# A change to a kernel

A Trainium2 kernel in raw Bass. Each change is traced through the code before it is run; then its result is given, and at the end why.

## The inputs

From the reference program:

~~~python
D_MODEL = 1024
BATCH = 1
SEQ = 256
DEPTH = 1
D_PLE = 256
D_ATTN = D_MODEL // 2
HEAD_DIM = 64
N_ATTN_HEADS = D_ATTN // HEAD_DIM
D_POOL = D_MODEL - D_ATTN
POOL_WINDOWS = (2, 4, 8, 16)
N_POOL_GROUPS = len(POOL_WINDOWS)
POOL_GROUP_DIM = D_POOL // N_POOL_GROUPS
D_MIX = D_ATTN + D_POOL
D_IN_PROJ = 3 * D_ATTN + D_POOL
MOBA_BLOCK = 256
MOBA_TOPK = 3
Q_CHUNK = 64
REL_BUCKETS = 32
REL_MAX_DIST = 128
N_EXPERT_GROUPS = 4
EXPERTS_PER_GROUP = 8
D_EXPERT = 512
TOP_K_INNER = 2
RMS_EPS = 1e-6
kernel_name = "hymba_moba_pool_hiermoe_block"
_drawn_inputs = setup_inputs
def setup_inputs(seed: int = 0) -> dict:
    key = jax.random.key(seed)
    ks = jax.random.split(key, 24)
    f32 = jnp.float32
    nrm = lambda k, shape, s: jax.random.normal(k, shape, f32) * s
    L, G, E = DEPTH, N_EXPERT_GROUPS, EXPERTS_PER_GROUP
    return {
        "x": nrm(ks[0], (BATCH, SEQ, D_MODEL), 1.0),
        "p": nrm(ks[1], (DEPTH, BATCH, SEQ, D_PLE), 1.0),
        "g_mix": 1.0 + nrm(ks[2], (L, D_MODEL), 0.05),
        "w_in": nrm(ks[3], (L, D_MODEL, D_IN_PROJ), D_MODEL ** -0.5),
        "w_pool": nrm(ks[4], (L, N_POOL_GROUPS, POOL_GROUP_DIM, POOL_GROUP_DIM), POOL_GROUP_DIM ** -0.5),
        "pool_scale": 1.0 + nrm(ks[5], (L, D_POOL), 0.1),
        "w_out": nrm(ks[6], (L, D_MIX, D_MODEL), D_MIX ** -0.5),
        "rel_bias": nrm(ks[7], (REL_BUCKETS, N_ATTN_HEADS), 0.5),
        "g_ffn": 1.0 + nrm(ks[8], (L, D_MODEL), 0.05),
        "w_r1": nrm(ks[9], (L, D_MODEL, G), D_MODEL ** -0.5),
        "b_r1": nrm(ks[10], (L, G), 0.01),
        "w_r2": nrm(ks[11], (L, G, D_MODEL, E), D_MODEL ** -0.5),
        "b_r2": nrm(ks[12], (L, G, E), 0.01),
        "w_gate": nrm(ks[13], (L, G, E, D_MODEL, D_EXPERT), D_MODEL ** -0.5),
        "w_up": nrm(ks[14], (L, G, E, D_MODEL, D_EXPERT), D_MODEL ** -0.5),
        "w_down": nrm(ks[15], (L, G, E, D_EXPERT, D_MODEL), D_EXPERT ** -0.5),
        "g_ple": 1.0 + nrm(ks[16], (L, D_MODEL), 0.05),
        "w_ple_proj": nrm(ks[17], (L, D_PLE, D_MODEL), D_PLE ** -0.5),
        "w_ple_gate": nrm(ks[18], (L, D_MODEL, D_MODEL), D_MODEL ** -0.5),
        "g_final": 1.0 + nrm(ks[19], (D_MODEL,), 0.05),
    }
def setup_inputs(seed=0):
    import zlib
    import numpy as np
    out = dict(_drawn_inputs(seed))
    spreads = {}
    factors = {'b_r1': 8.0, 'b_r2': 3.13, 'g_ple': 7.163}
    for name, (base, spread) in spreads.items():
        noise = np.random.default_rng([zlib.crc32(name.encode()), seed]).standard_normal(out[name].shape)
        drawn = base * np.exp(spread * noise) if base else spread * noise
        out[name] = __import__('jax').numpy.asarray(drawn.astype(out[name].dtype))
    for name, factor in factors.items():
        out[name] = (out[name] * factor).astype(out[name].dtype)
    return out
~~~

## The kernel

This version passes the check below. Parts that the changes do not touch are left out, as marked.

~~~python
from contextlib import ExitStack
import numpy as np
import concourse.bass as bass
from concourse import mybir
F32 = mybir.dt.float32
I32 = mybir.dt.int32
ALU = mybir.AluOpType
ACT = mybir.ActivationFunctionType
AX = mybir.AxisListType.X
P = 128
SEQ = 256
TILES = SEQ // P
D = 1024
HEADS, HEAD_DIM = 8, 64
D_ATTN = HEADS * HEAD_DIM
GROUPS, GROUP_EXPERTS, D_EXPERT = 4, 8, 512
EXPERTS = GROUPS * GROUP_EXPERTS
QUAD = 4
SLOTS = 32
QUADS_PER_STEP = 2
STEPS = EXPERTS // QUAD // QUADS_PER_STEP
PASSES = SEQ // SLOTS
D_PLE = 256
POOL_WINDOWS = (2, 4, 8, 16)
POOL_GROUPS = len(POOL_WINDOWS)
PAD = 16
BUCKETS, MAX_DIST = 32, 128
EPS = 1e-6
MASKED = -1e30
RING = 8
UNIT = 4096
W_IN_UNITS, W_OUT_UNITS, QUAD_UNITS = 4, 2, 12
EARLY = (2, 3, 4)
FIRST_EXPERT_UNIT = W_IN_UNITS + W_OUT_UNITS - len(EARLY)
STEP_UNITS = QUADS_PER_STEP * QUAD_UNITS
STEP_USES = STEP_UNITS // RING
EXPERT_UNITS = STEPS * STEP_UNITS
BIAS_ROW = 384
NO_SLOT = 1000.0
PLE_BANKS = ((4, 5), (6, 4))
C_IDENT, C_FLIP, C_EARLIER, C_ONES, C_SLOT, C_FIRST, C_EDGE = 0, 128, 256, 384, 512, 544, 576
C_KEPT = C_EDGE + POOL_GROUPS * PAD
def layer_kernel(nc, a, out):
    with ExitStack() as ctx:
        def sbuf(name, cols, dt=F32, rows=P):
            return ctx.enter_context(nc.sbuf_tensor(name, [rows, cols], dt))
        def sem(name):
            return ctx.enter_context(nc.semaphore(name))
        ring = ctx.enter_context(nc.sbuf_tensor("ring", [P, RING, UNIT], F32))
        x_sb = ctx.enter_context(nc.sbuf_tensor("x_sb", [P, TILES, D], F32))
        h_sb = ctx.enter_context(nc.sbuf_tensor("h_sb", [P, TILES, D], F32))
        hT = ctx.enter_context(nc.sbuf_tensor("hT", [P, 8, SEQ], F32))
# ... lines 53 to 57 left out
        gains = ctx.enter_context(nc.sbuf_tensor("gains", [P, 3, 8], F32))
        g_final = sbuf("g_final_sb", D)
        consts = sbuf("consts", C_KEPT)
        w_pool = ctx.enter_context(nc.sbuf_tensor("w_pool_sb", [P, POOL_GROUPS, P], F32))
        pool_scale = sbuf("pool_scale_sb", POOL_GROUPS)
        router = ctx.enter_context(nc.sbuf_tensor("router", [P, 8, GROUPS + EXPERTS], F32))
# ... lines 64 to 67 left out
        sum_sq = sbuf("sum_sq", 16)
        base = sbuf("base", 8)
        root = sbuf("root", 8)
        rstd = sbuf("rstd", 8)
        row_max = ctx.enter_context(nc.sbuf_tensor("row_max", [P, HEADS, TILES], F32))
        neg_max = ctx.enter_context(nc.sbuf_tensor("neg_max", [P, HEADS, TILES], F32))
        row_sum = ctx.enter_context(nc.sbuf_tensor("row_sum", [P, TILES, HEADS], F32))
        row_inv = ctx.enter_context(nc.sbuf_tensor("row_inv", [P, TILES, HEADS], F32))
        routing = sbuf("routing", 12 * TILES * EXPERTS)
        tiny = ctx.enter_context(nc.sbuf_tensor("tiny", [P, 16, TILES], F32))
        ranks = ctx.enter_context(nc.sbuf_tensor("ranks", [P, TILES, EXPERTS], F32))
# ... lines 79 to 82 left out
        earlier = consts[:, C_EARLIER:C_EARLIER + P]
# ... lines 84 to 101 left out
        ple = [v_area[:, :], hT[:, 0:4, :].rearrange("p c t -> p (c t)")]
# ... lines 103 to 123 left out
        scratch = attn_area[:, 0:1024]
        pT = attn_area[:, 1536:2048].rearrange("p (c t) -> p c t", c=2)
        p_sb = h_sb[:, 0, 512:1024].rearrange("p (t n) -> p t n", t=TILES)
        gateT = bias_area[:, :].rearrange("p (c t) -> p c t", c=8)
        mixT = hT
        psum = ctx.enter_context(nc.psum_tensor("psum", [P, 8, 512], F32))
        bias_dram = nc.dram_tensor("bias_by_distance", [HEADS, BIAS_ROW], F32, kind="Internal").ap()
# ... lines 131 to 140 left out
        squared, squared_vec, based, rooted, inverted, normed = map(
            sem, ("squared", "squared_vec", "based", "rooted", "inverted", "normed"))
# ... lines 143 to 151 left out
            sem, ("scores_ps", "scored", "exped", "probs_ps", "probs_sb"))
        attn_ps, attn_sb, attnT_ps, attnT_sb, mix_ps = map(
            sem, ("attn_ps", "attn_sb", "attnT_ps", "attnT_sb", "mix_ps"))
        logitsT_ps, logitsT_sb, logits_ps, exp_in, exp_out, chosen, rank_ps, routed = map(
            sem, ("logitsT_ps", "logitsT_sb", "logits_ps", "exp_in", "exp_out", "chosen", "rank_ps", "routed"))
        pT_ps, pT_sb, ple_ps, ple_sb = map(sem, ("pT_ps", "pT_sb", "ple_ps", "ple_sb"))
        open_ps, opened, final_x, final_out = map(
            sem, ("gate_logits_ps", "gate_opened", "final_x", "final_out"))
        names = ("selected", "sel_ready", "gath_ps", "xT_act", "xT_vec", "scat_ps", "scat_sb", "gate_ps", "silu_ready", "up_ps",
                 "hid_ready", "hidT_ps", "hidT_sb", "down_ps", "down_act", "down_vec", "scattered")
        early_in_0, early_in_1, early_in_2, early_in_3 = (sem(f"early_unit_in{i}") for i in range(4))
        x_added, copied_act = sem("x_added"), sem("copied_act")
        main_s = {n: sem("m_" + n) for n in names}
        more_s = {n: sem("o_" + n) for n in names}
# ... lines 166 to 175 left out
        p_dram = a["p"][0, 0].rearrange("(t p) n -> p t n", p=P)
        def ring_position(u, first_quad):
            return FIRST_EXPERT_UNIT + u + (len(EARLY) if first_quad and u < EARLY[0] else 0)
        def load_early(queue, which, experts, arrived):
            kind, part = divmod(EARLY[which], 4)
            for e in experts:
                places = early_place[which][e]
                n = 1024 // len(places)
                for i, place in enumerate(places):
                    queue.dma_start(place, (w_gate, w_up)[kind][0, part][:, e, n * i:n * i + n]).then_inc(arrived, 16)
        def broadcast(row):
            return row.rearrange("(o n) -> o n", o=1).broadcast_to([P, row.shape[0]])
        def unit(slot):
            return ring[:, slot, :]
        def expert_unit(slot):
            return unit(slot).rearrange("p (e n) -> p e n", e=QUAD)
        def squares(which, t):
            return 4 * which + 2 * t - (2 if which else 0)
        def half_of(v, t, half):
            return v[:, t, 512 * half:512 * half + 512]
        block = ctx.enter_context(nc.Block())
        @block.sync
        def _(sp):
            for t in range(TILES):
                sp.dma_start(x_sb[:, t, :], x_dram[t]).then_inc(x_in[t], 16)
            sp.dma_start(ident, a["consts"][:, 0:P]).then_inc(ident_in, 16)
            with nc.allow_non_contiguous_dma(reason="512 pairs of values"):
# ... lines 203 to 205 left out
            def load_w_in(i):
                sp.dma_start(unit(i), w_in[i]).then_inc(slot_in[i], 16)
# ... lines 208 to 227 left out
            for i in range(W_OUT_UNITS):
                s = W_IN_UNITS + i
                sp.dma_start(unit(s).rearrange("p (c n) -> p c n", c=4), w_out[1 - i]).then_inc(slot_in[s], 16)
            def load_step(step, quad0, arrived, free, base, units=range(STEP_UNITS), first_quad=False):
                for u in units:
                    q, i = divmod(u, QUAD_UNITS)
                    kind, part = divmod(i, 4)
                    w = (w_gate, w_up, w_down)[kind]
                    position = ring_position(u, first_quad)
                    sp.wait_ge(free, step * STEP_UNITS + position - base + 1)
                    sp.dma_start(expert_unit(position % RING), w[bass.ds(quad0 + q, 1), part][0]
                                 ).then_inc(arrived[position % RING], 16)
            in_ring = [u for u in range(STEP_UNITS) if u not in EARLY]
            load_step(0, 0, slot_in, ring_free, 0, in_ring[:RING], True)
            sp.wait_ge(ple_ps, 2 * TILES)
            sp.wait_ge(squared, squares(1, 1) + 2)
            load_early(sp, 1, range(QUAD), early_in_1)
            sp.wait_ge(x_added, 4)
            load_early(sp, 2, (0, 1), early_in_3)
            load_step(0, 0, slot_in, ring_free, 0, in_ring[RING:], True)
            with sp.Fori(1, STEPS) as step:
                load_step(step, step * QUADS_PER_STEP, slot_in, ring_free, 0)
            sp.wait_ge(routed, 1)
            with sp.If(sp.value_load(most_int[0:1, 0:1], min_val=0, max_val=SEQ) > SLOTS):
                sp.wait_ge(ring_free, RING + FIRST_EXPERT_UNIT + EXPERT_UNITS)
# ... lines 253 to 258 left out
                n = FIRST_EXPERT_UNIT + EXPERT_UNITS + i
                sp.wait_ge(ring_free, n + 1)
                sp.dma_start(unit(n % RING).rearrange("p (i n) -> p i n", i=2), w_ple_gate[i]
                             ).then_inc(slot_in[n % RING], 16)
            for t in range(TILES):
                for half in range(2):
                    sp.wait_ge(final_out, 2 * t + half + 1)
                    sp.dma_start(out_dram[t][:, 512 * half:512 * half + 512], half_of(h_sb, t, half)
                                 ).then_inc(out_done, 16)
            sp.wait_ge(out_done, 16 * 2 * TILES)
        @block.scalar
        def _(act):
            warmed = [0]
            def load_table(func):
                i = warmed[0]
                warmed[0] += 1
                act.activation(warm[:, i:i + 1], eps[:, 0:1], func)
            def square(which, t, half, source, ready, at):
                act.wait_ge(ready, at)
                n = squares(which, t) + half
                if n:
                    act.wait_ge(squared, n)
                column = 4 * which + 2 * t + half
                act.activation(scratch[:, 512 * half:512 * half + 512], source, ACT.Square,
                               accum_out=sum_sq[:, column:column + 1]).then_inc(squared, 1)
            def root_of(which, t):
                c = 2 * which + t
                if (which, t) == (0, 1):
                    act.wait_ge(squared_vec, 1)
                    part = eps[:, 0:1]
                else:
                    act.wait_ge(squared, squares(which, t) + 2)
                    act.wait_ge(based, max(c, 1))
                    part = base[:, c:c + 1]
                act.activation(root[:, c:c + 1], sum_sq[:, 2 * c + 1:2 * c + 2], ACT.Sqrt, scale=1.0 / D,
                               bias=part).then_inc(rooted, 1)
            def by_gain(which, dest, bank):
                for c in range(4):
                    last = act.activation(dest[:, c, :], psum[:, bank, P * c:P * c + P], ACT.Copy,
                                          scale=gains[:, which, c:c + 1])
                return last
            def turned_out(which, t, bank, dest):
                act.wait_ge(turned_ps, 4 * which + 2 * t + 1)
                by_gain(which, dest[:, 0:4, t * P:(t + 1) * P], bank).then_inc(turned_act, 1)
            act.wait_ge(vec, 1)
            load_table(ACT.Sqrt)
            for half in range(2):
                square(0, 0, half, half_of(x_sb, 0, half), x_in[0], 16)
            for t in range(TILES):
                root_of(0, t)
            act.wait_ge(inverted, 2)
            act.activation(h_sb[:, 1, :], x_sb[:, 1, :], ACT.Copy, scale=rstd[:, 1:2]).then_inc(scaled[1], 1)
            act.wait_ge(gains_in, 16)
            for t in range(TILES):
# ... lines 313 to 322 left out
            def exponents(h):
                act.wait_ge(scored, h + 1)
                if h >= 2:
                    act.wait_ge(probs_ps, h - 1)
                for t in range(TILES):
                    lo, hi = (0, 128) if t == 0 else (128, 384)
                    act.activation(probs[h % 2][:, lo:hi], scores[h % 2][:, lo:hi], ACT.Exp,
                                   bias=neg_max[:, h, t:t + 1], accum_out=row_sum[:, t, h:h + 1]).then_inc(exped, 1)
            def head_pair_out(pair):
                act.wait_ge(attnT_ps, pair + 1)
                act.copy(mixT[:, pair, :], psum[:, 7, 256:512]).then_inc(attnT_sb, 1)
# ... lines 334 to 351 left out
            def ple_out(t, half):
                act.wait_ge(ple_ps, 2 * t + half + 1)
                act.copy(ple[t][:, 512 * half:512 * half + 512], psum[:, PLE_BANKS[t][half], :]).then_inc(ple_sb, 1)
            act.wait_ge(later_gains_in, 32)
            for t in range(TILES):
# ... lines 357 to 363 left out
            for t in range(TILES):
                act.wait_ge(turned_ps, 4 + 2 * t + 2)
                act.wait_ge(inverted, 2 + t + 1)
                act.activation(h_sb[:, t, :], h_sb[:, t, :], ACT.Copy, scale=rstd[:, 2 + t:3 + t]).then_inc(normed, 1)
            ple_out(0, 0)
            ple_out(0, 1)
# ... lines 370 to 376 left out
            def moe_step(step, s):
                for q in range(QUADS_PER_STEP):
                    n = step * QUADS_PER_STEP + q
                    act.wait_ge(s["gath_ps"], n * 2 + 1)
                    by_gain(1, xT[:, 0:4, :], 6).then_inc(s["xT_act"], 1)
                    act.wait_ge(s["gate_ps"], n + 1)
                    act.activation(silu, psum[:, 4, :], ACT.Silu).then_inc(s["silu_ready"], 1)
                    act.wait_ge(s["hidT_ps"], n + 1)
                    act.copy(hiddenT[:, :, :], psum[:, 4, :].rearrange("p (c s) -> p c s", c=4)
                             ).then_inc(s["hidT_sb"], 1)
                    act.wait_ge(s["down_ps"], n + 1)
                    act.copy(down_sb[:, 0:512], psum[:, 6, :]).then_inc(s["down_act"], 1)
# ... lines 389 to 391 left out
            with act.If(act.value_load(most_int[0:1, 0:1], min_val=0, max_val=SEQ) > SLOTS):
                with act.Fori(0, PASSES - 1) as again:
                    with act.Fori(0, STEPS) as step:
                        moe_step(again * STEPS + step, more_s)
                act.wait_ge(more_s["scattered"], (PASSES - 1) * 2 * EXPERTS // QUAD)
                act.nop()
            load_table(ACT.Sqrt)
            for t in range(TILES):
                act.wait_ge(main_s["scattered"], 2 * EXPERTS // QUAD - 1 + t)
                act.copy(half_of(x_sb, t, 1), psum[:, 2 * t + 1, :]).then_inc(copied_act, 1)
            for t in range(TILES):
                turned_out(2, t, 4 + 2 * t, gateT)
            for t in range(TILES):
                for half in range(2):
                    square(2, t, half, half_of(x_sb, t, half), *((summed, 4 + t + 1), (copied_act, t + 1))[half])
                root_of(2, t)
            load_table(ACT.Sigmoid)
            for t in range(TILES):
                for half in range(2):
                    n = 2 * t + half
                    act.wait_ge(open_ps, n + 1)
                    act.wait_ge(inverted, 4 + t + 1)
                    act.activation(half_of(h_sb, t, half), psum[:, n, :], ACT.Sigmoid, scale=rstd[:, 4 + t:5 + t]
                                   ).then_inc(opened, 1)
                    if half:
                        load_table(ACT.Sqrt)
                    square(3, t, half, half_of(x_sb, t, half), final_x, n + 1)
                root_of(3, t)
                if t == 0:
                    load_table(ACT.Sigmoid)
        @block.gpsimd
        def _(pool):
            pool.memset(pool_area[:, 0:3 * width].rearrange("p (g t) -> p g t", g=3 * POOL_GROUPS)[:, :, 0:PAD], 0.0
                        ).then_inc(padded, 1)
            pool.wait_ge(bias_row_ready, 2)
            pool.dma_start(bias_dram[:, :], bias_row).then_inc(bias_out, 16)
            pool.wait_ge(bias_out, 16)
            skewed = bass.AP(tensor=bias_dram.tensor, offset=0, ap=[[1, P], [BIAS_ROW, HEADS], [1, SEQ]])
            pool.dma_start(bias_of, skewed).then_inc(bias_in, 16)
            pool.dma_start(p_sb, p_dram).then_inc(p_in, 16)
            pool.wait_ge(route_in, 16 * (3 + GROUPS))
            pool.tensor_copy(router[:, :, 0:GROUPS], r1_sb.rearrange("p i c g -> p (i c) g")
                             ).then_inc(router_ready, 1)
            for g in range(GROUPS):
                lo = GROUPS + g * GROUP_EXPERTS
                pool.tensor_copy(router[:, :, lo:lo + GROUP_EXPERTS],
                                 r2_sb[:, g, :, :].rearrange("p i (c e) -> p (i c) e", c=2)).then_inc(router_ready, 1)
            pool.wait_ge(consts_in, 16)
            pool.wait_ge(padded, 1)
            pool.wait_ge(z_act, 2)
            source, dest, n = u_pad, sum_a, 0
            for stage, w in enumerate(POOL_WINDOWS):
                half = w // 2
                pool.tensor_tensor(dest[:, stage:, PAD:], source[:, stage:, PAD:],
                                   source[:, stage:, PAD - half:PAD + SEQ - half], ALU.add).then_inc(pool_step, 1)
                n += 1
                pool.wait_ge(pool_step, n)
                sums = dest[:, stage, PAD:]
                pool.tensor_scalar(sums[:, PAD:], sums[:, PAD:], 1.0 / w, None, ALU.mult).then_inc(pool_step, 1)
                pool.tensor_tensor(sums[:, 0:PAD], sums[:, 0:PAD], edge[:, stage, :], ALU.mult).then_inc(pool_step, 1)
                n += 2
                pool.wait_ge(pool_step, n)
                pool.tensor_tensor(sums, sums, u_pad[:, stage, PAD:], ALU.subtract).then_inc(pooled, 1)
                source, dest = dest, (sum_b if dest is sum_a else sum_a)
            pool.wait_ge(pool_ps, POOL_GROUPS)
            load_early(pool, 0, (0, 1), early_in_0)
            pool.wait_ge(scored, HEADS)
            load_early(pool, 0, (2, 3), early_in_0)
            pool.dma_start(w_ple_sb, w_ple).then_inc(w_ple_in, 16)
            load_early(pool, 2, (2, 3), early_in_2)
            pool.wait_ge(main_s["scattered"], 2)
            pool.dma_start(g_final[:, :], broadcast(a["g_final"])).then_inc(tail_in, 16)
        @block.vector
        def _(dve):
            steps = [0]
            def done(ins):
                steps[0] += 1
                ins.then_inc(vec, 1)
                dve.wait_ge(vec, steps[0])
            dve.memset(filler, 0.0).then_inc(filler_ready, 1)
            done(dve.memset(eps[:, :], EPS))
            dve.memset(bias_row[:, SEQ:BIAS_ROW], MASKED).then_inc(bias_row_ready, 1)
            def base_of(which, t):
                c = 2 * which + t
                dve.wait_ge(squared, squares(which, t) + 1)
                dve.tensor_scalar(base[:, c:c + 1], sum_sq[:, 2 * c:2 * c + 1], 1.0 / D, EPS, ALU.mult, ALU.add
                                  ).then_inc(based, 1)
            def invert(which, t):
                c = 2 * which + t
                dve.wait_ge(rooted, c + 1)
                dve.reciprocal(rstd[:, c:c + 1], root[:, c:c + 1]).then_inc(inverted, 1)
                dve.wait_ge(inverted, c + 1)
                return rstd[:, c:c + 1]
            def by_gain(which, dest, bank):
                return dve.tensor_tensor(dest, psum[:, bank, :].rearrange("p (c s) -> p c s", c=4),
                                         gains[:, which, 4:8].unsqueeze(2).broadcast_to([P, 4, P]), ALU.mult)
            def turned_out(which, t, bank, dest):
                dve.wait_ge(turned_ps, 4 * which + 2 * t + 2)
                by_gain(which, dest[:, 4:8, t * P:(t + 1) * P], bank).then_inc(turned_vec, 1)
# ... lines 491 to 511 left out
            def biased(h):
                dve.wait_ge(scores_ps, h + 1)
                if h >= 2:
                    dve.wait_ge(exped, 2 * (h - 1))
                for t in range(TILES):
                    lo, hi = (0, 128) if t == 0 else (128, 384)
                    done(dve.tensor_tensor_reduce(scores[h % 2][:, lo:hi], psum[:, 4 + h % 2, lo:hi],
                                                  bias_of[:, h, 256 - (hi - lo):256], 1.0, 3 * MASKED, ALU.add,
                                                  ALU.max, row_max[:, h, t:t + 1]))
                dve.tensor_scalar(neg_max[:, h, :], row_max[:, h, :], -1.0, None, ALU.mult).then_inc(scored, 1)
# ... lines 522 to 558 left out
            def row(i):
                return small[:, i, :, :]
            def spread(v, n):
                return v.unsqueeze(2).broadcast_to([P, TILES, n])
# ... lines 563 to 573 left out
            def one_hot(values, n, top, dest, scratch, inverse=False):
                done(dve.tensor_reduce(top, values, AX, ALU.max))
                done(dve.tensor_tensor(dest, values, spread(top, n), ALU.is_equal))
                done(dve.tensor_tensor(dest, dest, first[:, 0:n].unsqueeze(1).broadcast_to([P, TILES, n]), ALU.mult))
                done(dve.tensor_reduce(scratch, dest, AX, ALU.max))
                done(dve.tensor_tensor(dest, dest, spread(scratch, n), ALU.not_equal if inverse else ALU.is_equal))
# ... lines 580 to 615 left out
            done(dve.tensor_reduce(most, psum[:, 7, 64:96], AX, ALU.max))
            def moe_step(step, quad0, s, moved_on=None, first_quad=False):
                if moved_on is not None:
                    dve.wait_ge(next_ranks, moved_on)
                for q in range(QUADS_PER_STEP):
                    n = step * QUADS_PER_STEP + q
                    e0 = (quad0 + q) * QUAD
                    def of_quad(v):
                        return v[:, :, bass.ds(e0, QUAD)].unsqueeze(3).broadcast_to([P, TILES, QUAD, SLOTS])
# ... lines 625 to 628 left out
                    if first_quad and q == 0:
                        work_out_gates()
                    dve.tensor_tensor(weighted, select, of_quad(gates), ALU.mult).then_inc(s["sel_ready"], 1)
                    dve.wait_ge(s["gath_ps"], n * 2 + 2)
                    by_gain(1, xT[:, 4:8, :], 7).then_inc(s["xT_vec"], 1)
# ... lines 634 to 636 left out
                    dve.wait_ge(s["up_ps"], n + 1)
                    dve.tensor_tensor(hidden, silu, psum[:, 5, :], ALU.mult).then_inc(s["hid_ready"], 1)
                    dve.wait_ge(s["down_ps"], n + 1)
                    dve.tensor_copy(down_sb[:, 512:1024], psum[:, 7, :]).then_inc(s["down_vec"], 1)
# ... lines 641 to 644 left out
            with dve.If(dve.value_load(most_int[0:1, 0:1], min_val=0, max_val=SEQ) > SLOTS):
                with dve.Fori(0, PASSES - 1) as again:
                    dve.tensor_scalar(ranks[:, :, :], ranks[:, :, :], float(-SLOTS), None, ALU.add
                                      ).then_inc(next_ranks, 1)
                    with dve.Fori(0, STEPS) as step:
                        moe_step(again * STEPS + step, step * QUADS_PER_STEP, more_s, again + 1)
                dve.wait_ge(more_s["scattered"], (PASSES - 1) * 2 * EXPERTS // QUAD)
                dve.nop()
            for t in range(TILES):
                dve.wait_ge(main_s["scattered"], 2 * EXPERTS // QUAD - 1 + t)
                dve.tensor_copy(half_of(x_sb, t, 0), psum[:, 2 * t, :]).then_inc(summed, 1)
            for t in range(TILES):
                turned_out(2, t, 5 + 2 * t, gateT)
            for t in range(TILES):
                base_of(2, t)
            for t in range(TILES):
                invert(2, t)
            dve.wait_ge(tail_in, 16)
            dve.wait_ge(ple_sb, 2 * TILES)
            for t in range(TILES):
                for half in range(2):
                    n = 2 * t + half
                    gate, x_half = half_of(h_sb, t, half), half_of(x_sb, t, half)
                    dve.wait_ge(opened, n + 1)
                    done(dve.tensor_tensor(gate, gate, ple[t][:, 512 * half:512 * half + 512], ALU.mult))
                    dve.tensor_tensor(x_half, x_half, gate, ALU.add).then_inc(final_x, 1)
                    if half == 0:
                        base_of(3, t)
                scale = invert(3, t)
                for half in range(2):
                    dve.scalar_tensor_tensor(out=half_of(h_sb, t, half), in0=half_of(x_sb, t, half), scalar=scale,
                                             in1=g_final[:, 512 * half:512 * half + 512], op0=ALU.mult,
                                             op1=ALU.mult).then_inc(final_out, 1)
        @block.tensor
        def _(pe):
            def pairs(v, t, c):
                i, c2 = divmod(c, 2)
                return v[:, t, 256 * i + c2:256 * i + 256:2]
            def turn(which, t, source):
                for c in range(8):
                    if c % 4 == 0 and which == 1:
                        pe.wait_ge(summed, 2 * t + c // 4 + 1)
                    elif c % 4 == 0:
                        pe.wait_ge(*((summed, 4 + t + 1), (copied_act, t + 1))[c // 4])
                    last = pe.transpose(psum[:, 4 + 2 * t + c // 4, P * (c % 4):P * (c % 4) + P],
                                        pairs(source, t, c), ident)
                    if (which, t, c) == (1, 0, 0):
                        last.then_inc(ring_free, 1)
                    if c % 4 == 3:
                        last.then_inc(turned_ps, 1)
            def stay_warm(bank, n):
                for _ in range(n):
                    pe.matmul(psum[:, bank, 0:P], filler, filler, start=True, stop=True)
# ... lines 698 to 706 left out
            pe.wait_ge(early_in, 32)
            pe.matmul(psum[0:HEADS, 7, 0:SEQ], rel_bias[:, :], bucket_of, start=True, stop=True).then_inc(bias_ps, 1)
            chunk_bank = {**{c: c // 2 for c in range(8)}, **{12 + g: 4 + g // 2 for g in range(4)}}
            order = [12, 13, 14, 15, 0, 1, 4, 5, 2, 3, 6, 7]
            w = [unit(i).rearrange("p (c n) -> p c n", c=2) for i in range(W_IN_UNITS)]
            def project(c, m):
                half = SEQ * (m % 2)
                return pe.matmul(psum[:, chunk_bank[m], half:half + SEQ], w[c // 2][:, c % 2, P * m:P * m + P],
                                 hT[:, c, :], start=(c == 0 and m % 2 == 0), stop=(c == 7), skip_group_check=True)
            def project_v(c, t):
                return pe.matmul(psum[:, 6 + t, :], hT[:, c, t * P:(t + 1) * P], w[c // 2][:, c % 2, 1024:1536],
                                 start=(c == 0), stop=(c == 7), skip_group_check=True)
# ... lines 719 to 731 left out
            def score(h):
                r = HEAD_DIM * (h % 2)
                q_h, k_h = (v[r:r + HEAD_DIM, h // 2, :] for v in (qT, kT))
                if h >= 2:
                    pe.wait_ge(scored, h - 1)
                pe.matmul(psum[:, 4 + h % 2, 0:128], q_h[:, 0:P], k_h[:, 0:P], start=True, stop=True)
                pe.matmul(psum[:, 4 + h % 2, 128:384], q_h[:, P:], k_h, start=True, stop=True).then_inc(scores_ps, 1)
            def mix(c, t, first_one, last_one):
                w_c = unit(W_IN_UNITS + 1 - c // 4).rearrange("p (c n) -> p c n", c=4)[:, c % 4, :]
                for half in range(2):
                    last = pe.matmul(psum[:, 2 * t + half, :], mixT[:, c, t * P:(t + 1) * P],
                                     w_c[:, 512 * half:512 * half + 512], start=first_one, stop=last_one,
                                     skip_group_check=True)
                    if last_one:
                        last.then_inc(mix_ps, 1)
            def turn_probs(h):
                pe.wait_ge(exped, 2 * (h + 1))
                if h >= 1:
                    pe.wait_ge(probs_sb, h)
                for i in range(3):
                    last = pe.transpose(psum[:, 6, P * i:P * i + P], probs[h % 2][:, P * i:P * i + P], ident)
                    if h + i == 0:
                        last.then_inc(ring_free, 1)
                last.then_inc(probs_ps, 1)
            def turn_pair(pair):
                pe.wait_ge(attn_sb, pair + 1)
                for t in range(TILES):
                    last = pe.transpose(psum[:, 7, 256 + P * t:256 + P * t + P],
                                        h_sb[:, t, pair * P:(pair + 1) * P], flip)
                last.then_inc(attnT_ps, 1)
            def attend(h):
                pe.wait_ge(probs_sb, h + 1)
                if h % 2 == 0 and h >= 2:
                    pe.wait_ge(attnT_sb, h // 2)
                o = psum[:, 7, 0:256].rearrange("p (t h d) -> p t h d", t=TILES, h=2)
                values = v_sb[:, :, h * HEAD_DIM:(h + 1) * HEAD_DIM]
                head_first = pe.matmul(o[:, 0, h % 2, :], probsT[h % 2][:, 0:P], values[:, 0, :], start=True, stop=True)
                if h == POOL_GROUPS - 1:
                    head_first.then_inc(ring_free, 1)
                pe.matmul(o[:, 1, h % 2, :], probsT[h % 2][:, P:2 * P], values[:, 0, :], start=True, stop=False)
                pe.matmul(o[:, 1, h % 2, :], probsT[h % 2][:, 2 * P:], values[:, 1, :], start=False, stop=True
                          ).then_inc(attn_ps, 1)
# ... lines 774 to 829 left out
            def embed(t, half, c):
                last = pe.matmul(psum[:, PLE_BANKS[t][half], :], pT[:, c, t * P:(t + 1) * P],
                                 w_ple_sb[:, c, 512 * half:512 * half + 512], start=(c == 0), stop=(c == 1))
                if c == 1:
                    last.then_inc(ple_ps, 1)
# ... lines 835 to 856 left out
            embed(1, 1, 1)
            def add_x(t, half):
                pe.matmul(psum[:, 2 * t + half, :], ident, half_of(x_sb, t, half), start=False, stop=False,
                          skip_group_check=True).then_inc(x_added, 1)
            add_x(0, 0)
            add_x(0, 1)
# ... lines 863 to 867 left out
            pe.matmul(psum[:, 7, 64:96], ones, taken[:, 0, :], start=True, stop=False)
            pe.matmul(psum[:, 7, 64:96], ones, taken[:, 1, :], start=False, stop=True).then_inc(rank_ps, 1)
            add_x(1, 0)
            pe.wait_ge(ple_sb, 2 * TILES)
            def moe_step(step, s, arrived, free, base, first_quad=False):
                def unit_in(u):
                    if first_quad and u in EARLY:
                        which = EARLY.index(u)
                        for arrived_early, n_parts in (((early_in_0, 4),), ((early_in_1, 4),),
                                                       ((early_in_2, 3), (early_in_3, 2)))[which]:
                            pe.wait_ge(arrived_early, 16 * n_parts)
                        return [[v[:, lo:lo + 512] for v in places for lo in range(0, v.shape[1], 512)]
                                for places in early_place[which]]
                    position = ring_position(u, first_quad)
                    pe.wait_ge(arrived[position % RING],
                               step * (16 * STEP_USES) + 16 * ((position - base) // RING + 1))
                    return [[expert_unit(position % RING)[:, e, lo:lo + 512] for lo in (0, 512)]
                            for e in range(QUAD)]
                def strips(bank, lhsT, w_u, part, start, stop, used_before):
                    for e in range(QUAD):
                        last = pe.matmul(psum[SLOTS * e:SLOTS * e + SLOTS, bank, :],
                                         lhsT[:, SLOTS * e:SLOTS * e + SLOTS], w_u[e][part],
                                         start=start, stop=stop, skip_group_check=True)
                        if used_before and e == 0:
                            last.then_inc(free, 1)
                    return last
                for q in range(QUADS_PER_STEP):
                    n = step * QUADS_PER_STEP + q
                    pe.wait_ge(s["selected"], n + 1)
                    for c in range(8):
                        for t in range(TILES):
                            last = pe.matmul(psum[:, 6 + c // 4, P * (c % 4):P * (c % 4) + P], pairs(h_sb, t, c),
                                             select[:, t, :, :], start=(t == 0), stop=(t == 1))
                        if c % 4 == 3:
                            last.then_inc(s["gath_ps"], 1)
                    if first_quad and q == 0:
                        add_x(1, 1)
                    pe.wait_ge(s["xT_act"], n + 1)
                    for kind, name in enumerate(("gate_ps", "up_ps")):
                        for i in range(4):
                            if (kind, i) == (0, 2):
                                pe.wait_ge(s["sel_ready"], n + 1)
                                for t in range(TILES):
# ... lines 911 to 924 left out
                        last = pe.transpose(psum[:, 4, P * c:P * c + P], hidden[:, P * c:P * c + P], ident)
                        if c == 0:
                            last.then_inc(free, 1)
                    last.then_inc(s["hidT_ps"], 1)
                    pe.wait_ge(s["hidT_sb"], n + 1)
                    for i in range(4):
                        w_u = unit_in(q * QUAD_UNITS + 8 + i)
                        for half in range(2):
                            last = strips(6 + half, hiddenT[:, i, :], w_u, half, i == 0, i == 3,
                                          half == 0 and i > 0)
                    last.then_inc(s["down_ps"], 1)
                    pe.wait_ge(s["down_act"], n + 1)
                    pe.wait_ge(s["down_vec"], n + 1)
# ... lines 938 to 955 left out
            for t in range(TILES):
                turn(2, t, x_sb)
            w_g = []
            for n in range(FIRST_EXPERT_UNIT + EXPERT_UNITS, FIRST_EXPERT_UNIT + EXPERT_UNITS + 2):
                pe.wait_ge(slot_in[n % RING], 16 * (n // RING + 1))
                w_g.append(unit(n % RING).rearrange("p (c n) -> p c n", c=4))
            for t in range(TILES):
                pe.wait_ge(turned_act, 5 + t)
                pe.wait_ge(turned_vec, 5 + t)
                for half in range(2):
                    for c in range(8):
                        last = pe.matmul(psum[:, 2 * t + half, :], gateT[:, c, t * P:(t + 1) * P],
                                         w_g[c // 4][:, c % 4, 512 * half:512 * half + 512],
                                         start=(c == 0), stop=(c == 7))
                    last.then_inc(open_ps, 1)
def constant_table():
    import math
    table = np.zeros((P, C_KEPT + SEQ), np.float32)
    table[:, C_IDENT:C_IDENT + P] = np.eye(P)
    table[:, C_EARLIER:C_EARLIER + P] = np.triu(np.ones((P, P)), 1)
    table[:, C_ONES:C_ONES + P] = 1.0
    table[:, C_SLOT:C_SLOT + SLOTS] = np.arange(SLOTS)
    table[:, C_FIRST:C_FIRST + EXPERTS] = EXPERTS - np.arange(EXPERTS)
    for g, w in enumerate(POOL_WINDOWS):
        table[:, C_EDGE + PAD * g:C_EDGE + PAD * (g + 1)] = 1.0 / np.minimum(np.arange(PAD) + 1, w)
    table[:, C_FLIP:C_FLIP + P] = np.eye(P)[::-1]
    distance = SEQ - 1 - np.arange(SEQ)
    exact = BUCKETS // 2
    far = np.log(np.maximum(distance, 1).astype(np.float32) / np.float32(exact))
    far = far / np.float32(math.log(MAX_DIST / exact)) * np.float32(BUCKETS - exact)
    bucket = np.where(distance < exact, distance, np.minimum(exact + far.astype(np.int32), BUCKETS - 1))
    table[bucket, C_KEPT + np.arange(SEQ)] = 1.0
    return table
INPUTS = ["x", "p", "g_mix", "w_in", "w_pool", "pool_scale", "w_out", "rel_bias", "g_ffn", "w_r1", "b_r1", "w_r2",
          "b_r2", "w_gate", "w_up", "w_down", "g_ple", "w_ple_proj", "w_ple_gate", "g_final"]
def kernel(**inputs):
# ... lines 992 to 995 left out
    for name in [*INPUTS, "consts"]:
        array = constant_table() if name == "consts" else np.ascontiguousarray(inputs[name])
        arrays[f"in_{name}"] = array
        aps[name] = nc.dram_tensor(f"in_{name}", array.shape, mybir.dt.from_np(array.dtype), kind="ExternalInput").ap()
    out = nc.dram_tensor("out_x", (1, SEQ, D), F32, kind="ExternalOutput").ap()
# ... lines 1001 to 1004 left out
~~~

## The check

Each version is built for the chip and then run in the instruction-level simulator with its race detector on. The run must end, and the outputs must be finite and agree with the reference within bounds. A version can fail by a data race, a semaphore race, a deadlock, NaN or inf, wrong values, a read of memory that it has not written, or a refusal by the build. The simulator fills memory that was never written with NaN and refuses most reads of bytes that still belong to an earlier tile. The race detector takes semaphore waits and drains, with what follows from them, as order. Queue order serves between TensorE's matmuls and transposes, except in the row-tile case below; on another engine it does not order a compute instruction's write after an earlier compute instruction's read, whatever the distance. It also counts as data races, when nothing orders them, two engines on one PSUM bank and 32-partition quadrant, reads included; two matmuls from different row tiles of one tiling mode into one bank and quadrant; and two Pool instructions in which different Q7 cores both read or both write the same 16 partitions, the cores being counted from each operand's start partition. A wait on an engine's compute instruction covers its earlier compute instructions. Most reads of SBUF or PSUM bytes last written under another tensor's name are refused, padding included.

## Change 1, to the kernel above

~~~diff
--- before.py
+++ after.py
@@ -37,6 +37,7 @@
 EXPERT_UNITS = STEPS * STEP_UNITS
 BIAS_ROW = 384
 NO_SLOT = 1000.0
+PIECES = ((0, 0, 512, 0), (0, 512, 1024, 1), (1, 0, 512, 2), (1, 512, 768, 3), (1, 768, 1024, 0))
 PLE_BANKS = ((4, 5), (6, 4))
 C_IDENT, C_FLIP, C_EARLIER, C_ONES, C_SLOT, C_FIRST, C_EDGE = 0, 128, 256, 384, 512, 544, 576
 C_KEPT = C_EDGE + POOL_GROUPS * PAD
@@ -155,8 +156,8 @@
         logitsT_ps, logitsT_sb, logits_ps, exp_in, exp_out, chosen, rank_ps, routed = map(
             sem, ("logitsT_ps", "logitsT_sb", "logits_ps", "exp_in", "exp_out", "chosen", "rank_ps", "routed"))
         pT_ps, pT_sb, ple_ps, ple_sb = map(sem, ("pT_ps", "pT_sb", "ple_ps", "ple_sb"))
-        open_ps, opened, final_x, final_out = map(
-            sem, ("gate_logits_ps", "gate_opened", "final_x", "final_out"))
+        open_ps, opened, final_x, gained, final_out, final_out_act = map(
+            sem, ("gate_logits_ps", "gate_opened", "final_x", "gained", "final_out", "final_out_act"))
         names = ("selected", "sel_ready", "gath_ps", "xT_act", "xT_vec", "scat_ps", "scat_sb", "gate_ps", "silu_ready", "up_ps",
                  "hid_ready", "hidT_ps", "hidT_sb", "down_ps", "down_act", "down_vec", "scattered")
         early_in_0, early_in_1, early_in_2, early_in_3 = (sem(f"early_unit_in{i}") for i in range(4))
@@ -191,6 +192,8 @@
             return unit(slot).rearrange("p (e n) -> p e n", e=QUAD)
         def squares(which, t):
             return 4 * which + 2 * t - (2 if which else 0)
+        def sum_column(which, t, part):
+            return 2 if part == 2 else 4 * which + 2 * t + part
         def half_of(v, t, half):
             return v[:, t, 512 * half:512 * half + 512]
         block = ctx.enter_context(nc.Block())
@@ -239,11 +242,15 @@
                                  ).then_inc(arrived[position % RING], 16)
             in_ring = [u for u in range(STEP_UNITS) if u not in EARLY]
             load_step(0, 0, slot_in, ring_free, 0, in_ring[:RING], True)
+            sp.wait_ge(squared, squares(1, 1) + 2)
+            load_early(sp, 1, (0,), early_in_1)
+            sp.wait_ge(logitsT_ps, 1)
+            load_early(sp, 1, (2,), early_in_1)
             sp.wait_ge(ple_ps, 2 * TILES)
-            sp.wait_ge(squared, squares(1, 1) + 2)
-            load_early(sp, 1, range(QUAD), early_in_1)
-            sp.wait_ge(x_added, 4)
-            load_early(sp, 2, (0, 1), early_in_3)
+            load_early(sp, 1, (1, 3), early_in_1)
+            for t in range(TILES):
+                sp.wait_ge(x_added, 2 * t + 2)
+                load_early(sp, 2, (t,), early_in_3)
             load_step(0, 0, slot_in, ring_free, 0, in_ring[RING:], True)
             with sp.Fori(1, STEPS) as step:
                 load_step(step, step * QUADS_PER_STEP, slot_in, ring_free, 0)
@@ -262,7 +269,7 @@
                              ).then_inc(slot_in[n % RING], 16)
             for t in range(TILES):
                 for half in range(2):
-                    sp.wait_ge(final_out, 2 * t + half + 1)
+                    sp.wait_ge(*((final_out_act, 1) if (t, half) == (1, 0) else (final_out, min(2 * t + half + 1, 3))))
                     sp.dma_start(out_dram[t][:, 512 * half:512 * half + 512], half_of(h_sb, t, half)
                                  ).then_inc(out_done, 16)
             sp.wait_ge(out_done, 16 * 2 * TILES)
@@ -273,13 +280,13 @@
                 i = warmed[0]
                 warmed[0] += 1
                 act.activation(warm[:, i:i + 1], eps[:, 0:1], func)
-            def square(which, t, half, source, ready, at):
+            def square(which, t, part, source, ready, at):
                 act.wait_ge(ready, at)
-                n = squares(which, t) + half
+                n = squares(which, t) + part
                 if n:
                     act.wait_ge(squared, n)
-                column = 4 * which + 2 * t + half
-                act.activation(scratch[:, 512 * half:512 * half + 512], source, ACT.Square,
+                column = sum_column(which, t, part)
+                act.activation(scratch[:, 0:source.shape[1]], source, ACT.Square,
                                accum_out=sum_sq[:, column:column + 1]).then_inc(squared, 1)
             def root_of(which, t):
                 c = 2 * which + t
@@ -287,10 +294,12 @@
                     act.wait_ge(squared_vec, 1)
                     part = eps[:, 0:1]
                 else:
-                    act.wait_ge(squared, squares(which, t) + 2)
-                    act.wait_ge(based, max(c, 1))
+                    extra = int((which, t) == (3, 1))
+                    act.wait_ge(squared, squares(which, t) + 2 + extra)
+                    act.wait_ge(based, max(c, 1) + extra)
                     part = base[:, c:c + 1]
-                act.activation(root[:, c:c + 1], sum_sq[:, 2 * c + 1:2 * c + 2], ACT.Sqrt, scale=1.0 / D,
+                column = sum_column(which, t, 2 if (which, t) == (3, 1) else 1)
+                act.activation(root[:, c:c + 1], sum_sq[:, column:column + 1], ACT.Sqrt, scale=1.0 / D,
                                bias=part).then_inc(rooted, 1)
             def by_gain(which, dest, bank):
                 for c in range(4):
@@ -406,19 +415,22 @@
                     square(2, t, half, half_of(x_sb, t, half), *((summed, 4 + t + 1), (copied_act, t + 1))[half])
                 root_of(2, t)
             load_table(ACT.Sigmoid)
-            for t in range(TILES):
-                for half in range(2):
-                    n = 2 * t + half
-                    act.wait_ge(open_ps, n + 1)
-                    act.wait_ge(inverted, 4 + t + 1)
-                    act.activation(half_of(h_sb, t, half), psum[:, n, :], ACT.Sigmoid, scale=rstd[:, 4 + t:5 + t]
-                                   ).then_inc(opened, 1)
-                    if half:
-                        load_table(ACT.Sqrt)
-                    square(3, t, half, half_of(x_sb, t, half), final_x, n + 1)
-                root_of(3, t)
-                if t == 0:
-                    load_table(ACT.Sigmoid)
+            for n, (t, lo, hi, bank) in enumerate(PIECES):
+                act.wait_ge(open_ps, n + 1)
+                act.wait_ge(inverted, 4 + t + 1)
+                act.activation(h_sb[:, t, lo:hi], psum[:, bank, 0:hi - lo],
+                               ACT.Sigmoid, scale=rstd[:, 4 + t:5 + t]).then_inc(opened, 1)
+                if hi == D:
+                    load_table(ACT.Sqrt)
+                square(3, t, n - 2 * t, x_sb[:, t, lo:hi], final_x, n + 1)
+                if hi == D:
+                    root_of(3, t)
+                    if t == 0:
+                        load_table(ACT.Sigmoid)
+            act.wait_ge(gained, 1)
+            act.wait_ge(inverted, 8)
+            act.activation(half_of(h_sb, 1, 0), half_of(h_sb, 1, 0), ACT.Copy, scale=rstd[:, 7:8]
+                           ).then_inc(final_out_act, 1)
         @block.gpsimd
         def _(pool):
             pool.memset(pool_area[:, 0:3 * width].rearrange("p (g t) -> p g t", g=3 * POOL_GROUPS)[:, :, 0:PAD], 0.0
@@ -661,20 +673,28 @@
                 invert(2, t)
             dve.wait_ge(tail_in, 16)
             dve.wait_ge(ple_sb, 2 * TILES)
-            for t in range(TILES):
-                for half in range(2):
-                    n = 2 * t + half
-                    gate, x_half = half_of(h_sb, t, half), half_of(x_sb, t, half)
-                    dve.wait_ge(opened, n + 1)
-                    done(dve.tensor_tensor(gate, gate, ple[t][:, 512 * half:512 * half + 512], ALU.mult))
-                    dve.tensor_tensor(x_half, x_half, gate, ALU.add).then_inc(final_x, 1)
-                    if half == 0:
-                        base_of(3, t)
-                scale = invert(3, t)
-                for half in range(2):
-                    dve.scalar_tensor_tensor(out=half_of(h_sb, t, half), in0=half_of(x_sb, t, half), scalar=scale,
-                                             in1=g_final[:, 512 * half:512 * half + 512], op0=ALU.mult,
-                                             op1=ALU.mult).then_inc(final_out, 1)
+            for n, (t, lo, hi, _) in enumerate(PIECES):
+                gate, x_part = h_sb[:, t, lo:hi], x_sb[:, t, lo:hi]
+                dve.wait_ge(opened, n + 1)
+                done(dve.tensor_tensor(gate, gate, ple[t][:, lo:hi], ALU.mult))
+                dve.tensor_tensor(x_part, x_part, gate, ALU.add).then_inc(final_x, 1)
+                if lo == 0:
+                    base_of(3, t)
+                    if t == 1:
+                        dve.wait_ge(final_x, n + 1)
+                        dve.tensor_tensor(gate, x_part, g_final[:, lo:hi], ALU.mult).then_inc(gained, 1)
+                elif hi < D:
+                    dve.wait_ge(squared, squares(3, 1) + 2)
+                    dve.wait_ge(based, 7)
+                    column = sum_column(3, 1, 1)
+                    dve.scalar_tensor_tensor(out=base[:, 7:8], in0=sum_sq[:, column:column + 1], scalar=1.0 / D,
+                                             in1=base[:, 7:8], op0=ALU.mult, op1=ALU.add).then_inc(based, 1)
+                else:
+                    scale = invert(3, t)
+                    for half in range(t, 2):
+                        dve.scalar_tensor_tensor(out=half_of(h_sb, t, half), in0=half_of(x_sb, t, half), scalar=scale,
+                                                 in1=g_final[:, 512 * half:512 * half + 512], op0=ALU.mult,
+                                                 op1=ALU.mult).then_inc(final_out, 1)
         @block.tensor
         def _(pe):
             def pairs(v, t, c):
@@ -900,8 +920,8 @@
                                              select[:, t, :, :], start=(t == 0), stop=(t == 1))
                         if c % 4 == 3:
                             last.then_inc(s["gath_ps"], 1)
-                    if first_quad and q == 0:
-                        add_x(1, 1)
+                        if first_quad and (q, c) == (0, 3):
+                            add_x(1, 1)
                     pe.wait_ge(s["xT_act"], n + 1)
                     for kind, name in enumerate(("gate_ps", "up_ps")):
                         for i in range(4):
@@ -928,6 +948,8 @@
                     last.then_inc(s["hidT_ps"], 1)
                     pe.wait_ge(s["hidT_sb"], n + 1)
                     for i in range(4):
+                        if i:
+                            stay_warm(5, 5)
                         w_u = unit_in(q * QUAD_UNITS + 8 + i)
                         for half in range(2):
                             last = strips(6 + half, hiddenT[:, i, :], w_u, half, i == 0, i == 3,
@@ -959,15 +981,16 @@
             for n in range(FIRST_EXPERT_UNIT + EXPERT_UNITS, FIRST_EXPERT_UNIT + EXPERT_UNITS + 2):
                 pe.wait_ge(slot_in[n % RING], 16 * (n // RING + 1))
                 w_g.append(unit(n % RING).rearrange("p (c n) -> p c n", c=4))
-            for t in range(TILES):
+            for n, (t, lo, hi, bank) in enumerate(PIECES):
+                if n >= 4:
+                    pe.wait_ge(opened, n - 3)
                 pe.wait_ge(turned_act, 5 + t)
                 pe.wait_ge(turned_vec, 5 + t)
-                for half in range(2):
-                    for c in range(8):
-                        last = pe.matmul(psum[:, 2 * t + half, :], gateT[:, c, t * P:(t + 1) * P],
-                                         w_g[c // 4][:, c % 4, 512 * half:512 * half + 512],
-                                         start=(c == 0), stop=(c == 7))
-                    last.then_inc(open_ps, 1)
+                for c in range(8):
+                    last = pe.matmul(psum[:, bank, 0:hi - lo],
+                                     gateT[:, c, t * P:(t + 1) * P], w_g[c // 4][:, c % 4, lo:hi],
+                                     start=(c == 0), stop=(c == 7))
+                last.then_inc(open_ps, 1)
 def constant_table():
     import math
     table = np.zeros((P, C_KEPT + SEQ), np.float32)
~~~

### Trace

1. Hunks in order.
- `PIECES`: five (t, lo, hi, bank) pieces; tile 1's second half is split into 256-column pieces on banks 3 and 0.
- New semaphores `gained`, `final_out_act`.
- `sum_column`: part 2 maps to `sum_sq` column 2.
- SP: the `load_early(sp, 1, ...)` experts are split over three waits (`squared`, `logitsT_ps`, `ple_ps`); `load_early(sp, 2, (t,))` waits `x_added >= 2t+2`.
- SP output waits: (1,0) on `final_out_act`, the others on `final_out` capped at 3.
- ACT `square`: writes `scratch[:, 0:n]` always; `root_of(3,1)` waits one more on `squared` and `based`.
- ACT tail over `PIECES`, plus a Copy scaling `h_sb[:,1,0:512]`.
- DVE tail over `PIECES`, plus the `gained` product and an extra `base[:,7]` update.
- PE: `add_x(1,1)` moved to after c=3 of the gather; `stay_warm(5, 5)` in the down loop; final matmuls over `PIECES`.

2. `squared` counts. `squares`: (0,0)=0, (1,0)=2, (1,1)=4, (2,0)=6, (2,1)=8, (3,0)=10, (3,1)=12. Parts `n - 2*t` are 0,1 for t=0 and 0,1,2 for t=1. Waits are 10, 11, 12, 13, 14, each the count after the previous square; the total is 15. `root_of(3,1)` waits 12+2+1=15, which matches. Are the `scratch[:, 0:n]` rewrites ordered? `if n: act.wait_ge(squared, n)` holds each square behind the one before, and n=0 has no predecessor.

3. `sum_sq` columns. For which=3: 12, 13, 14, 15, then 2. Column 2 belongs to (0,1) part 0. No ACT square runs for (0,1), and `root_of(0,1)` reads column 3 with `eps`. Any earlier writer of column 2 would sit in lines 491 to 511, which are left out. Such a write lies before `inverted >= 8`-era waits on DVE, since ACT waits `inverted >= 5` before the tail, and a wait on a DVE instruction covers its earlier ones. The accumulator output is written by the Square itself before `root_of(3,1)` reads it under `squared >= 15`.

4. `based` counts. `root_of` in the passing code waits `max(c,1)`, so base_of for c=0,2,3,4,5,6,7 gives 1 to 7. The extra instruction makes 8, and `root_of(3,1)` waits 7+1=8. The update waits `based >= 7` before reading `base[:,7:8]` and `squared >= 14` before reading column 15. Value: col14/D + EPS, plus col15/D, plus col2/D in the Sqrt, which covers all 1024 columns. Both inputs are SBUF from partition 0, with an immediate scalar.

5. Cycle check of the tail. n=2: ACT sigmoid (opened 3), DVE mult and add (final_x 3), `base_of(3,1)` waits squared 13, given by ACT's square waiting final_x 3. n=3: opened 4, final_x 4, squared 14, based 8. n=4: opened 5, final_x 5, squared 15, rooted 8, inverted 8. ACT's last Copy waits `gained >= 1` and `inverted >= 8`, both reachable. At n=2, ACT waits `inverted >= 6`, already met. Every wait has its producer upstream.

6. `h_sb[:,1,0:512]` accesses. The sigmoid writes it; DVE reads and writes it after `opened >= 3`; the add reads it. The `gained` instruction overwrites it: is that write ordered after the add's read? `dve.wait_ge(final_x, n + 1)` does it, and also orders the read of `x_part`. ACT's in-place Copy follows `gained`, and SP's store follows `final_out_act`. ACT's square reads `x_sb[:,1,0:512]` at the same time, read against read in SBUF. The result is x·g_final·rstd, as before.

7. `final_out`. t=0 gives 2 increments, t=1 with `range(1, 2)` gives 1, total 3. SP waits 1, 2, and min(4,3)=3 for (1,1). The last instruction overwrites `h_sb[:,1,512:1024]` after `inverted >= 8`, which follows rooted 8, squared 15 and final_x 5, so both adds of pieces 3 and 4 have completed.

8. PSUM bank 0 for piece 4. It was written by piece 0 and read by the first sigmoid; `pe.wait_ge(opened, n - 3)` gives `opened >= 1`, covering that read. `start=(c == 0)` clears bank 0's bits, and c=1..7 accumulate on columns 0:256. Piece 3 stays on bank 3, and banks 0 to 2 keep their earlier first use and waits. ACT reads bank 3 or 2 while PE writes bank 0, a different bank.

9. `stay_warm(5, 5)` writes `psum[:, 5, 0:128]`. The last printed reader is DVE's `hidden = silu * psum[:, 5, :]`, which increments `hid_ready`. The transposes of `hidden` need that semaphore; their wait is in lines 911 to 924, left out. The printed `pe.wait_ge(s["hidT_sb"], n + 1)` follows those transposes, so the filler comes later than that read. The strips write column tiles of banks 6 and 7, not bank 5, and the Trainium skill (PSUM — Partial Sum Buffer) forbids sharing a bank only between different row tiles. Whether bank 5 is used between the down matmuls and the next up group (lines 938 to 955, and `scat_ps` in lines 911 to 924) is not printed. The new instructions carry no increments, so `free` counts are unchanged.

10. `add_x(1,1)` moved. It accumulates into bank 3 with `start=False`; the gather groups use banks 6 and 7, so no bits of bank 3 are cleared. It still follows `add_x(1, 0)`, `ple_sb >= 4` and `selected`; no wait stood between the old and new positions. The `x_added` order stays (0,0), (0,1), (1,0), (1,1).

11. Early loads. `early_place` is defined in left-out lines. Printed evidence: unit 2's experts 0 and 1 waited `x_added >= 4`, and now expert t waits 2t+2, the count after both `add_x` reads of `x_sb[:, t]`. Expert 0 of unit 1 keeps the `squared >= 6` wait, which covers the last use of `scratch` in that phase, but loses `ple_ps >= 4`. Expert 2 waits `logitsT_ps >= 1` instead; experts 1 and 3 keep both waits by SP's sequence. `pT` sits at `attn_area[:, 1536:2048]`, read until `ple_ps` 4. Whether experts 0 and 2 overlap `pT` or another live buffer cannot be read from the printed lines. The arrival totals stay 64 on `early_in_1` and 32 on `early_in_3`, and PE waits for the full totals, so no partial count is waited on. `logitsT_ps` comes from PE before the expert steps that need these loads.

12. Weighing. Steps 2 to 8 and 10 close on printed lines, with counts 15, 8, 3 and 5 consistent. No fault follows from the printed code. The riskiest printed new access is piece 4's rewrite of bank 0, closed by `pe.wait_ge(opened, n - 3)`. The remaining exposure is the earlier DMA writes of step 11 and bank 5 in step 9, where a data race would be the failure. The version is expected to pass.

Verdict before the run: it passes the check (chance of passing: 72 in 100).

### Result

The version passed the check.

## Why change 1 passed

A near version failed with a data race:

~~~text
PsumBankConflict: PSUM bank conflict (core 0): Activation READ(psum) and the earlier PE WRITE(psum) both use PSUM bank 3, partitions 0-31, and nothing orders them: the earlier instruction is PE instruction #1458 and engine Activation is only synchronized with PE instructions through #1450.
Prior Instruction I-2803 :  PE Matmult out=[dt.float32@psum_set+1792:[[4096, 128], [1, 256]]] in=[dt.float32@ring_set+20224:[[32768, 128], [1, 256]], dt.float32@bias_area_set+1920:[[2048, 128], [1, 128]]] start_tensor_calc=False stop_tensor_calc=True tile_size=(128, 128) tile_position=(0, 0)  update:S[gate_logits_ps]++1
[cut]
~~~

From that version to this one (the hunks that bear on the fault; one other is left out):

~~~diff
--- before.py
+++ after.py
@@ -38,5 +38,5 @@
 BIAS_ROW = 384
 NO_SLOT = 1000.0
-PIECES = ((0, 0, 512), (0, 512, 1024), (1, 0, 512), (1, 512, 768), (1, 768, 1024))
+PIECES = ((0, 0, 512, 0), (0, 512, 1024, 1), (1, 0, 512, 2), (1, 512, 768, 3), (1, 768, 1024, 0))
 PLE_BANKS = ((4, 5), (6, 4))
 C_IDENT, C_FLIP, C_EARLIER, C_ONES, C_SLOT, C_FIRST, C_EDGE = 0, 128, 256, 384, 512, 544, 576
@@ -416,8 +416,8 @@
                 root_of(2, t)
             load_table(ACT.Sigmoid)
-            for n, (t, lo, hi) in enumerate(PIECES):
+            for n, (t, lo, hi, bank) in enumerate(PIECES):
                 act.wait_ge(open_ps, n + 1)
                 act.wait_ge(inverted, 4 + t + 1)
-                act.activation(h_sb[:, t, lo:hi], psum[:, 2 * t + lo // 512, lo % 512:lo % 512 + hi - lo],
+                act.activation(h_sb[:, t, lo:hi], psum[:, bank, 0:hi - lo],
                                ACT.Sigmoid, scale=rstd[:, 4 + t:5 + t]).then_inc(opened, 1)
                 if hi == D:
@@ -982,11 +982,13 @@
                 pe.wait_ge(slot_in[n % RING], 16 * (n // RING + 1))
                 w_g.append(unit(n % RING).rearrange("p (c n) -> p c n", c=4))
-            for t, lo, hi in PIECES:
+            for n, (t, lo, hi, bank) in enumerate(PIECES):
+                if n >= 4:
+                    pe.wait_ge(opened, n - 3)
                 pe.wait_ge(turned_act, 5 + t)
                 pe.wait_ge(turned_vec, 5 + t)
                 for c in range(8):
-                    last = pe.matmul(psum[:, 2 * t + lo // 512, lo % 512:lo % 512 + hi - lo],
+                    last = pe.matmul(psum[:, bank, 0:hi - lo],
                                      gateT[:, c, t * P:(t + 1) * P], w_g[c // 4][:, c % 4, lo:hi],
-                                     start=(c == 0 and lo % 512 == 0), stop=(c == 7), skip_group_check=True)
+                                     start=(c == 0), stop=(c == 7))
                 last.then_inc(open_ps, 1)
 def constant_table():
~~~

The weak place is the split of tile 1's columns 512 to 1024 into two pieces. In the near version both sat in bank `2 * t + lo // 512` = 3, at columns 0:256 and 256:512. The sigmoid of piece 3 waits only `open_ps >= 4`, so it reads bank 3 while PE may be writing piece 4 there. The message fits: the prior matmul writes 256 columns at `psum_set+1792` = 3·512 + 256 and increments `gate_logits_ps`, and ACT is synchronized through #1450, eight instructions before #1458, one c loop. The message does not print the ACT line, but the waits fix it: the sigmoid of piece 3 reads bank 3 behind `open_ps >= 4`, while the sigmoid of piece 4 waits `open_ps >= 5`, which covers #1458.

The rule, stated by the check and by the Trainium skill (PSUM — Partial Sum Buffer): two engines may not use one bank and quadrant unordered, even at disjoint columns. On trn2 that raises `PSUM_COLLISION`, and colliding reads can return wrong data.

The passing `PIECES` ends in `(1, 768, 1024, 0)`, so PE writes bank 0 while ACT reads bank 3. Piece 0's sigmoid read bank 0 earlier; `pe.wait_ge(opened, n - 3)`, 1 at n=4, orders the rewrite after it. A version without that wait: not run. This version on a chip: not run.

The trace in hindsight. The forecast was right. Step 8 decided it: piece 4 goes to bank 0 behind `opened >= 1`, while ACT reads other banks. Step 5 holds: "At n=2, ACT waits `inverted >= 6`"; the wait is `4 + t + 1`, 6 for t=1, which is correct on recount, as are 15, 8 and 3. The semaphore counts of the trace hold. Step 8 lists too few banks: PE waits only `opened >= 1`, so ACT may also be reading bank 1 while bank 0 is rewritten, which is still a different bank. Step 9 says that a bank is barred only between different row tiles; that holds for two TensorE writes alone, since two different engines on one bank and quadrant collide as well. Steps 3, 9 and 11 rested on left-out lines: an earlier writer of column 2, the `hid_ready` wait and other uses of bank 5, and `early_place`. The pass settles these for the simulator's check only: no race was reported for `stay_warm(5, 5)` or the earlier early loads.

To carry over. When a matmul output is split into finer pieces so that another engine can start reading early, check that the piece being read and the piece being written lie in different PSUM banks, since disjoint columns of one bank and quadrant still collide. Where a bank is reused for that, find the PE wait that covers that bank's last reader: on its semaphore, on a later compute instruction of its engine, or on an instruction of another engine that has waited for it.
